# A change to a kernel

A Trainium2 kernel in raw Bass. Each change is traced through the code before it is run; then its result is given, and at the end why.

## The inputs

From the reference program:

~~~python
D_MODEL = 1024
BATCH = 1
SEQ = 512
DEPTH = 1
HEAD_DIM = 64
DIL_GROUPS = ((128, 1), (512, 4), (2048, 16))
DIL_HEADS_PER_GROUP = 4
N_DIL_HEADS = DIL_HEADS_PER_GROUP * len(DIL_GROUPS)
N_SB_HEADS = 8
DIL_WIDTH = N_DIL_HEADS * HEAD_DIM
DIL_OUT_WIDTH = DIL_HEADS_PER_GROUP * HEAD_DIM
SB_WIDTH = N_SB_HEADS * HEAD_DIM
D_FF = 4 * D_MODEL
BLOCK = 128
RMS_EPS = 1e-6
NEG_INF = -1e30
IN_COLS = 3 * DIL_WIDTH + 3 * SB_WIDTH + 2 * D_MODEL
SPLITS = (DIL_WIDTH, 2 * DIL_WIDTH, 3 * DIL_WIDTH,
          3 * DIL_WIDTH + SB_WIDTH, 3 * DIL_WIDTH + 2 * SB_WIDTH, 3 * DIL_WIDTH + 3 * SB_WIDTH,
          3 * DIL_WIDTH + 3 * SB_WIDTH + D_MODEL)
CHUNK = 64
N_META = 16
EPS = 1e-6
POOL_WIDTH = 512
POOL_GROUPS = 4
POOL_GROUP_DIM = POOL_WIDTH // POOL_GROUPS
POOL_WINDOWS = (2, 4, 8, 16)
GLA_HEADS = 4
GLA_DK = 64
GLA_DV = 128
GLA_KEY = GLA_HEADS * GLA_DK
GLA_VAL = GLA_HEADS * GLA_DV
GLA_GATE_RANK = 16
GLA_TAU = 16.0
D_FF_2 = 4 * D_MODEL
def setup_inputs(seed=0):
    out = dict(first_inputs(seed))
    for name, value in second_inputs(seed + 1).items():
        if name != "x":
            out[name + "_2"] = value
    return out
def setup_inputs(seed=0):
    import zlib
    import numpy as np
    out = dict(_drawn_inputs(seed))
    spreads = {}
    factors = {'norm_mix_g': 4.122,
     'b_gate': 8.0,
     'b_gate_2': 3.797,
     'gla_norm_2': 4.107,
     'norm_mlp_g': 4.287}
    for name, (base, spread) in spreads.items():
        noise = np.random.default_rng([zlib.crc32(name.encode()), seed]).standard_normal(out[name].shape)
        drawn = base * np.exp(spread * noise) if base else spread * noise
        out[name] = __import__('jax').numpy.asarray(drawn.astype(out[name].dtype))
    for name, factor in factors.items():
        out[name] = (out[name] * factor).astype(out[name].dtype)
    return out
~~~

## The kernel

This version passes the check below. Parts that the changes do not touch are left out, as marked.

~~~python
from contextlib import ExitStack
import concourse.bass as bass
from concourse import mybir
F32 = mybir.dt.float32
F32R = mybir.dt.float32r
I32 = mybir.dt.int32
BF16 = mybir.dt.bfloat16
U32 = mybir.dt.uint32
ALU = mybir.AluOpType
ACT = mybir.ActivationFunctionType
AX_X = mybir.AxisListType.X
P = 128
DM = 1024
KT = DM // P
S1 = 512
META = 16
S2 = META + S1
ONE, ALL, REAL = 1, 2, 3
HALF2 = S2 // 2
DH = 64
# ... lines 21 to 24 left out
EPS = 1.0e-6
# ... lines 26 to 29 left out
CH, NCH = 64, 9
PADL = NCH * CH
# ... lines 32 to 34 left out
LEVELS = (64, 32, 16, 8, 4, 2)
WINDOWS = (2, 4, 8, 16)
G_MLP, G_FIN, G_MIX2, G_FFN2, G_FIN2, B_GATE, B_GATE2, POOL_SC, GLA_G, G_MIX, NVEC = (
# ... lines 38 to 40 left out
T2_K, T2_LR, T2_Q, T2_A, T2_V, T2_R, T2_PM, T2_GY = (
    T2, T2 + 2, T2 + 3, T2 + 5, T2 + 9, T2 + 13, T2 + 17, T2 + 18)
T2_GB = T2_GY + 16
T2_GO = T2_GB + 8
# ... lines 45 to 49 left out
N2_POOL, N2_PM, N2_O, N2_M, N2_FFN = N2_MIX + 8, N2_MIX + 12, N2_MIX + 16, N2_MIX + 20, N2_MIX + 28
N2_HID = N2_FFN + 8
def staged(n):
    return n + 1 - sum(KT for n0 in (N_MIX, N_MLP, N2_MIX, N2_FFN) if n0 < n)
def make_loads():
    loads, t = [], 0
    def add(name, at, kt, slabs):
# ... lines 57 to 59 left out
    def wide(name, base, tiles, kt=KT):
# ... lines 61 to 97 left out
def make_between():
    between = {t: [] for t in range(T2, T2_MLP)}
    between[T2_LR + 1] += [("gate_up",)]
    between[T2_LR + 2] += [("decay",)]
    for g in range(4):
        between[T2_A + g + 2] += [("pool_split", g)]
        between[T2_V + g + 1] += [("v_rows", g)]
    units = 2 * (len(LEVELS) + 3)
    t = T2_A
    for y in range(units + 2):
        if y < units:
            between[t] += [("unit_d", y)]
        if 0 <= y - 1 < units:
            between[t] += [("unit_qk", y - 1)]
        if 0 <= y - 2 < units:
            between[t] += [("unit_mm", y - 2)]
        t += 1
        if t == T2_PM:
            t += 1
# ... lines 117 to 131 stand in the diff
    between = make_between()
    slab = {}
    for p, (_, _, kt, n, t) in enumerate(loads):
        for i in range(n):
            slab[t + i] = (p, i, kt, n)
    def weight_view(name, at, kt, cols):
        if name == "pool_mix":
            return d["w_pool_mix_2"][0].rearrange("g c e -> c g e")
        if name in ("mlp_out", "mlp_out_2"):
            c, i = at
# ... lines 142 to 148 left out
    with ctx:
        def sb(name, shape, dt=F32):
            return ctx.enter_context(nc.sbuf_tensor(name, shape, dt))
        def sem(name):
            return ctx.enter_context(nc.semaphore(name))
        X = sb("X", [P, KT, S2])
# ... lines 155 to 159 left out
        SQ = sb("SQ", [P, 2, META + S2])
        SS, RS = sb("SS", [P, S2]), sb("RS", [P, S2])
        ident, ones = sb("ident", [P, P]), sb("ones", [P, P])
        vecT = sb("vecT", [P, NVEC])
        halfb = sb("halfb", [P, 16])
        wgu = sb("wgu", [32, 256])
        stat = sb("stat", [P, 5, 16])
        ebe = sb("ebe", [P, 2, NCH])
        masks = sb("masks", [P, 6, CH])
# ... lines 169 to 171 left out
        ps = ctx.enter_context(nc.psum_tensor("ps", [P, 8, 512], F32))
        def region(at, *shape):
            n = 1
            for s in shape:
                n *= s
            assert at + n <= AR, (at, shape)
            v = arena[:, at:at + n]
            if len(shape) == 2:
                v = v.rearrange("p (a b) -> p a b", a=shape[0])
            return v
# ... lines 182 to 206 left out
        k2, q2 = region(0, 2, PADL), region(1152, 2, S1)
        bS = region(2176, 2, PADL)
        la = region(3328, 2, PADL)
        Kn = region(3328, 2, CH * 8)
        GB2 = region(0, 8, S1)
# ... lines 212 to 231 stand in the diff
        msq = region(10264, KT, META)
        RS1 = region(4480, S1)
        wsum = SQ
        Y = region(0, 8, S1)
        ON = region(4096, 4, DM)
# ... lines 237 to 239 left out
        r_tok = stat[:, 4, 0:4]
        params_in, gain_in = sem("params_in"), sem("gain_in")
        x_in = [sem(f"x_in{i}") for i in range(4)]
        w_landed = [sem("w_landed0"), sem("w_landed1")]
        w_first, xt_copied_act = sem("w_first"), sem("xt_copied_act")
        x_summed, x_diag = sem("x_summed"), sem("x_diag")
        hi_ready, lo_ready = sem("hi_ready"), sem("lo_ready")
        slab_done, evac_done = sem("slab_done"), sem("evac_done")
        f_ready, hi_split, act_ready = sem("f_ready"), sem("hi_split"), sem("act_ready")
        sq_ready, ss_done = sem("sq_ready"), sem("ss_done")
        stat_done, ms_ready, sqrt_ready, rstd_ready = (
            sem("stat_done"), sem("ms_ready"), sem("sqrt_ready"), sem("rstd_ready"))
        consts_ready, pool_step = sem("consts_ready"), sem("pool_step")
        di_ready, dist_step = sem("di_ready"), sem("dist_step")
        bias_ready = sem("bias_ready")
        gain_psum, gain_ready, late_scaled = sem("gain_psum"), sem("gain_ready"), sem("late_scaled")
        vec_psum, vec_ready, halfb_ready = sem("vec_psum"), sem("vec_ready"), sem("halfb_ready")
        xt_psum, xt_copied, meta_psum, meta_copied = (
            sem("xt_psum"), sem("xt_copied"), sem("meta_psum"), sem("meta_copied"))
        vtrans_done, vnat_copied = sem("vtrans_done"), sem("vnat_copied")
        gate_done = sem("gate_done")
        scores_done, logits_done, max_done, negmax_ready, probs_ready = (
            sem("scores_done"), sem("logits_done"), sem("max_done"), sem("negmax_ready"), sem("probs_ready"))
        pt_psum, pt_copied, pv_done, rden_done, o_norm = (
            sem("pt_psum"), sem("pt_copied"), sem("pv_done"), sem("rden_done"), sem("o_norm"))
        oT_psum, oa_hi, oa_ready = sem("oT_psum"), sem("oa_hi"), sem("oa_ready")
        sb_scores, sb_rest, sb_take, sb_scan, sb_probs = (
            sem("sb_scores"), sem("sb_rest"), sem("sb_take"), sem("sb_scan"), sem("sb_probs"))
        restart_ready, futureb_ready = sem("restart_ready"), sem("futureb_ready")
        sb_pt_psum, sb_pt_copied, sb_pv = sem("sb_pt_psum"), sem("sb_pt_copied"), sem("sb_pv")
        ob_hi, ob_ready = sem("ob_hi"), sem("ob_ready")
        gain2_ready, meta_sum, meta_hi, meta_split = (
            sem("gain2_ready"), sem("meta_sum"), sem("meta_hi"), sem("meta_split"))
        sq2_ready, ss2_done, sqrt1_ready, ms1_step = (
            sem("sq2_ready"), sem("ss2_done"), sem("sqrt1_ready"), sem("ms1_step"))
        x_normed = sem("x_normed")
        zeros2_ready = sem("zeros2_ready")
        gu_psum, u_ready, u_abs, u_exp, u_ln, la_ready, bs_ready, ebe_ready = (
            sem("gu_psum"), sem("u_ready"), sem("u_abs"), sem("u_exp"), sem("u_ln"), sem("la_ready"),
            sem("bs_ready"), sem("ebe_ready"))
        vr_psum, vr_copied = sem("vr_psum"), sem("vr_copied")
# ... lines 281 to 289 stand in the diff
            sem("y_ready"), sem("y_psum"), sem("y_copied"), sem("y_low"), sem("y_high"), sem("out_done"))
        def dense_psum(t, kind):
            if kind == ONE:
                return ps[:, t % 2, :]
            bank = 2 * ((t + 1) % 2)
# ... lines 295 to 303 stand in the diff
            return ps[:, bank:bank + 2, :].rearrange("p a b -> p (a b)")
        def width(kind):
            return S2 if kind == ALL else S1
        def raw_half(p_slot, half, kt, n):
            return raw[:, p_slot, 0:kt * n * P].rearrange("p (k n) -> p k n", k=kt)[
                :, :, half * P:(half + 1) * P]
        def raw_slab(t):
            p, half, kt, n = slab[t]
            return raw_half(p % 2, half, kt, n)
        def lr_slab(col):
            return w_slab(wh, T2_LR % 2, KT)[:, :, col:col + 16]
        def w_slab(w, slot, kt):
            return w[:, slot, 0:kt * P].rearrange("p (k n) -> p k n", k=kt)
# ... lines 317 to 334 left out
        def level_ref(y):
            l, j = y // 2, y % 2
            c0 = 1 if l < len(LEVELS) else 0
            b = LEVELS[l] if l < len(LEVELS) else CH
            at = b // 2 - 1 if l < len(LEVELS) else CH - 1
            v = bS[:, j, c0 * CH:(c0 + 8) * CH].rearrange("p (a b) -> p a b", b=b)
            return v, v[:, :, at:at + 1].to_broadcast([P, S1 // b, b]), b
        U_DIAG, U_END, U_START = 2 * len(LEVELS), 2 * len(LEVELS) + 2, 2 * len(LEVELS) + 4
# ... lines 343 to 348 left out
        def _(sp):
            def load_x(i):
                at = slice(i * 256, (i + 1) * 256)
# ... lines 352 to 364 left out
            def load(p):
                name, at, kt, n, t = loads[p]
# ... lines 367 to 371 left out
            def mlp_loads(which, w1, w2):
                t0, _, p0 = MLPS[which]
                with sp.Fori(0, CHUNKS - 1) as c:
                    for i in range(8):
                        sp.wait_ge(lo_ready, t0 + 16 * c + 2 * i - 2)
                        if i < 4:
                            src = w1[:, bass.ds(c * DM + i * 256, 256)]
                        else:
                            src = w2[bass.ds(c * DM, DM), (i - 4) * 256:(i - 3) * 256]
# ... lines 381 to 410 left out
        def _(pool):
# ... lines 412 to 422 left out
            for c in range(4):
                rows = slice(32 * c, 32 * c + 32)
# ... lines 425 to 506 left out
        def _(act):
            def convert(t):
                if t >= T_END:
                    return
                p, half, kt, n = slab[t]
# ... lines 512 to 524 left out
            def square(norm, m, kind):
# ... lines 526 to 528 left out
                src = X[:, m, S2 - width(kind):S2]
# ... lines 530 to 622 left out
            for a in range(4):
                if a >= 1:
                    act.wait_ge(x_summed, a)
                act.activation(SQ[:, :, :].rearrange("p a b -> p (a b)")[:, 0:DM], xnat[:, a, :], ACT.Square,
                               accum_out=stat[:, 4, 4 + a:5 + a]).then_inc(x_summed, 1)
# ... lines 628 to 646 left out
            def dil_exp(u):
# ... lines 648 to 650 left out
                for b in range(2):
                    x = 2 * u + b
                    act.activation(Lg[u % 2][:, b, 0:ncol], Lg[u % 2][:, b, 0:ncol], ACT.Exp,
                                   bias=stat[:, 1, x:x + 1], scale=0.125,
                                   accum_out=stat[:, 2, x:x + 1]).then_inc(probs_ready, 1)
            def dil_copy(u):
# ... lines 657 to 660 left out
                act.activation(PT[:, :, 0:c1 + 2 * P], ps[:, 4:6, 0:c1 + 2 * P], ACT.Copy).then_inc(pt_copied, 1)
            def oa_hi_copy(k):
                act.wait_ge(oT_psum, k + 1)
                act.activation(oa_view(Bh, 3 - k), oT_view, ACT.Copy).then_inc(oa_hi, 1)
# ... lines 665 to 692 left out
            def sb_copy(w):
# ... lines 694 to 697 left out
                act.activation(PTb[:, :, 0:nk], ps[:, 4:6, 0:nk], ACT.Copy).then_inc(sb_pt_copied, 1)
            def ob_hi_copy(k):
                n = 3 - k
                act.wait_ge(sb_pv, 4 * k + 4)
                act.activation(Bh[:, 2:6, n * P:(n + 1) * P],
                               ps[:, ob_bank(n), :].rearrange("p (a b) -> p a b", a=4), ACT.Copy).then_inc(ob_hi, 1)
# ... lines 704 to 721 left out
            act.preload_act_table(ACT.Sqrt)
# ... lines 723 to 725 left out
                feed(1, N_MLP + m, m, G_MLP, ONE, Bh, lambda: act.wait_ge(evac_done, T_OUT + m + 1))
            convert(T_MLP + 1)
            stats(1)
            mlp(ONE)
            def decay_exp():
# ... lines 731 to 737 stand in the diff
                    act.wait_ge(u_abs, j + 1)
                    act.activation(e, e, ACT.Exp, scale=-1.0).then_inc(u_exp, 1)
                    act.wait_ge(u_exp, j + 1)
                    act.activation(e, e, ACT.Ln, bias=1.0).then_inc(u_ln, 1)
                for j in range(2):
                    act.wait_ge(bs_ready, j + 1)
                    act.activation(ebe[:, j, :], bS[:, j, CH - 1:PADL:CH], ACT.Exp, scale=1.0 / TAU)\
                       .then_inc(ebe_ready, 1)
            def job(what):
                kind = what[0]
                if kind == "decay":
# ... lines 749 to 760 stand in the diff
                    if l == U_DIAG // 2:
                        return
                    x = exp_no(y)
                    e = Ed[:, x % 2, :]
                    if y < U_START:
# ... lines 766 to 769 left out
                    else:
                        act.wait_ge(qk_ready, y - 2 + 1)
                        act.activation(e, bS[:, j, CH:], ACT.Exp, scale=1.0 / TAU).then_inc(d_exp, 1)
                elif kind == "unit_mm":
                    y = what[1]
# ... lines 775 to 793 stand in the diff
                    split(n, Ah[:, h, 0:S1], F[:, n % 2, 0:S1])
                elif kind == "pool_split":
                    g = what[1]
                    n = N2_POOL + g
                    split(n, Ah[:, g, 0:S1], F[:, n % 2, 0:S1])
            def evac(t):
# ... lines 800 to 803 left out
                elif T2_R <= t < T2_PM:
# ... lines 805 to 808 left out
                    act.activation(G2[:, i % 2, :], sr[:, i, :], ACT.Tanh, scale=0.5).then_inc(silu_tanh, 1)
# ... lines 810 to 813 left out
                elif T2_GO <= t < T2_OUT:
                    n = N2_M + t - T2_GO
                    if t == T2_GO:
                        act.wait_ge(slab_done, T2_GO)
                    split(n, Bh[:, t - T2_GO, 0:S1], F[:, n % 2, 0:S1])
            for t in range(T2, T2_OUT):
                if t > T2:
                    convert(t + 1)
                if t == T2:
                    act.wait_ge(ms_ready, 3)
                    act.activation(RS[:, :], RS[:, :], ACT.Sqrt).then_inc(sqrt_ready, 1)
                    act.activation(RS1, RS1, ACT.Sqrt).then_inc(sqrt1_ready, 1)
# ... lines 826 to 837 left out
            act.activation(r_tok, r_tok, ACT.Sqrt).then_inc(sqrt_ready, 1)
# ... lines 839 to 844 left out
        def _(dve):
# ... lines 846 to 856 left out
            def split(n, lo, src, hi):
                dve.wait_ge(hi_split, n + 1)
                dve.tensor_tensor(lo, src, hi, ALU.subtract).then_inc(act_ready, 1)
            def add_square(norm, m, kind):
# ... lines 861 to 864 left out
                dve.tensor_tensor(SS[:, 0:w], SS[:, 0:w], SQ[:, f % 2, 0:w], ALU.add).then_inc(ss_done, 1)
# ... lines 866 to 1003 left out
            def qkv_a(t, src):
# ... lines 1005 to 1007 left out
                dst = qa[:, i, :] if i < 6 else ka[:, i - 6, :] if i < 12 else vt[:, i % 2, :]
# ... lines 1009 to 1021 left out
            for t in range(T_QKV_A + 3, T_GATE_A + 1):
                dve.wait_ge(slab_done, t)
                dst, src = qkv_a(t - 1, dense_psum(t - 1, ONE))
# ... lines 1025 to 1123 left out
            for m in range(KT):
# ... lines 1125 to 1131 left out
                dve.tensor_tensor(f, f, GA[:, m, :], ALU.add).then_inc(f_ready, 1)
# ... lines 1133 to 1144 left out
            def first_stats():
                dve.wait_ge(stat_done, 3)
                dve.tensor_scalar(RS1, ps[:, 7, :], 1.0 / DM, EPS, ALU.mult, ALU.add).then_inc(ms1_step, 1)
                dve.wait_ge(ms1_step, 1)
                dve.tensor_scalar(RS[:, META:S2], RS1, EPS, None, ALU.mult).then_inc(ms1_step, 1)
# ... lines 1150 to 1155 left out
                dve.reciprocal(RS[:, :], RS[:, :]).then_inc(rstd_ready, 1)
                dve.wait_ge(rstd_ready, 3)
            def residual(m):
                if m == 0:
                    dve.wait_ge(sqrt1_ready, 1)
                    dve.reciprocal(RS1, RS1).then_inc(ms1_step, 1)
# ... lines 1162 to 1168 left out
            def silu(i):
                dve.wait_ge(silu_tanh, i + 1)
                dve.scalar_tensor_tensor(out=sr[:, i, :], in0=G2[:, i % 2, :], scalar=1.0, in1=sr[:, i, :],
                                         op0=ALU.add, op1=ALU.mult).then_inc(silu_done, 1)
            def evac(t):
# ... lines 1174 to 1177 left out
                elif t < T2_A:
                    dve.wait_ge(slab_done, t + 1)
                    dve.scalar_tensor_tensor(out=q2[:, t - T2_Q, :], in0=dense_psum(t, REAL), scalar=0.125,
                                             in1=RS[:, META:S2], op0=ALU.mult, op1=ALU.mult).then_inc(evac_done, 1)
# ... lines 1182 to 1190 left out
                elif t == T2_PM:
                    dve.wait_ge(slab_done, t + 1)
                    for g in range(4):
                        n = N2_PM + g
                        dve.wait_ge(act_ready, n - 1)
                        dve.tensor_scalar(F[:, n % 2, 0:S1], pool_bank(g), vecT[:, POOL_SC + g:POOL_SC + g + 1], None,
                                          ALU.mult).then_inc(f_ready, 1)
                        if g >= 1:
                            mixed_lo(g - 1)
                    dve.wait_ge(f_ready, staged(N2_PM + 3))
# ... lines 1201 to 1203 left out
                elif t < T2_GB:
                    i = t - T2_GY
                    if i == 0:
                        dve.wait_ge(silu_done, 4)
                    if i % 4 < 2:
                        scaled(t, G2[:, i % 2, :], REAL)
# ... lines 1210 to 1216 stand in the diff
                elif t < T2_OUT:
                    m = t - T2_GO
                    n = N2_M + m
                    f, g = F[:, n % 2, 0:S1], G2[:, m % 2, :]
                    gated(t, 24 + m, GB2[:, m, :], g, REAL)
# ... lines 1222 to 1224 left out
                    dve.tensor_tensor(f, ma[:, m, :], g, ALU.add).then_inc(f_ready, 1)
            def job(what):
                kind = what[0]
                if kind == "gate_up":
                    for j in range(2):
                        dve.wait_ge(gu_psum, j + 1)
                        dve.tensor_scalar(tokens(UU[:, j, :], 2), ps[:, 4 + 2 * j:6 + 2 * j, 0:HALF2],
                                          vecT[:, B_GATE2 + j:B_GATE2 + j + 1], None, ALU.add).then_inc(u_ready, 1)
# ... lines 1233 to 1241 left out
                elif kind == "unit_d":
# ... lines 1243 to 1247 left out
                    if x >= 2:
                        dve.wait_ge(qk_ready, (y - 2 if y < U_DIAG else y - 4) + 1)
                    dve.tensor_tensor(Ed[:, x % 2, :].rearrange("p (a b) -> p a b", b=b), v, ref, ALU.subtract)\
                       .then_inc(d_ready, 1)
                elif kind == "unit_qk":
                    y = what[1]
                    l, j = y // 2, y % 2
                    if l == U_DIAG // 2:
                        dve.sem_inc(qk_ready, 1)
# ... lines 1257 to 1260 left out
                    if y < U_DIAG:
# ... lines 1262 to 1264 left out
                        dve.tensor_tensor(Kp[:, j, :], k2[:, j, CH:], e, ALU.mult).then_inc(qk_ready, 1)
                    elif y < U_START:
                        dve.wait_ge(mm_done, U_DIAG - 2 + j + 1)
                        dve.tensor_tensor(Kp[:, j, :], k2[:, j, 0:8 * CH], e, ALU.mult).then_inc(qk_ready, 1)
                    else:
                        dve.tensor_tensor(Qs[:, j, :], q2[:, j, :], e, ALU.mult).then_inc(qk_ready, 1)
                    dve.wait_ge(qk_ready, y + 1)
                elif kind == "unit_mm":
                    y = what[1]
                    l, j = y // 2, y % 2
# ... lines 1275 to 1289 stand in the diff
                    dve.wait_ge(ebe_ready, 2)
# ... lines 1291 to 1297 stand in the diff
                        else:
                            ins = dve.scalar_tensor_tensor(out=dst, in0=st[:, j, (c - 1) * P:c * P],
                                                           scalar=ebe[:, j, c:c + 1], in1=kv,
# ... lines 1301 to 1331 stand in the diff
                    w = WINDOWS[g]
                    n = N2_POOL + g
                    f = F[:, n % 2, 0:S1]
                    dve.wait_ge(win_done, (g + 1) * (g + 2) // 2)
                    dve.scalar_tensor_tensor(out=f, in0=wsum[:, g % 2, META:S2], scalar=1.0 / w,
                                             in1=apad[:, g % 2, META:], op0=ALU.mult, op1=ALU.subtract)\
                       .then_inc(f_ready, 1)
# ... lines 1339 to 1371 left out
            dve.tensor_scalar(r_tok, ps[:, 7, 0:4], 1.0 / DM, EPS, ALU.mult, ALU.add).then_inc(ms_ready, 1)
            dve.wait_ge(sqrt_ready, 5)
            dve.reciprocal(r_tok, r_tok).then_inc(rstd_ready, 1)
# ... lines 1375 to 1380 left out
        def _(pe):
# ... lines 1382 to 1511 left out
            def dil_scores(u):
# ... lines 1513 to 1515 left out
                for b in range(2):
                    rows = slice(DH * b, DH * b + DH)
                    pe.matmul(ps[:, 2 + b, 0:c1], qa[rows, jp, n * P:(n + 1) * P],
                              ka[rows, jp, (n + 1 - nb) * P:(n + 1) * P], start=True, stop=True)
                for g in (1, 2):
                    i, col = 2 * g + jp, c1 + (g - 1) * w
                    for c in range(4):
                        for b in range(2):
                            rows = slice(DH * b, DH * b + DH)
# ... lines 1525 to 1542 left out
            def dil_pv(u):
# ... lines 1544 to 1549 left out
                for b in range(2):
                    j = 2 * jp + b
                    for i in range(nb):
                        pe.matmul(ps[:, 7, j * DH:(j + 1) * DH], PT[:, b, i * P:(i + 1) * P],
                                  Vna[:, n + 1 - nb + i, j * DH:(j + 1) * DH], start=(i == 0), stop=False,
                                  skip_group_check=True)
                    for g in (1, 2):
                        head, col = 4 * g + j, c1 + (g - 1) * P
                        for c in range(4):
                            mm = pe.matmul(ps[32 * c:32 * c + 32, 7, j * DH:(j + 1) * DH],
                                           PT[0:w, b, col + 32 * c:col + 32 * c + 32],
                                           Vna[0:w, c, head * DH:(head + 1) * DH], start=False, stop=(g == 2),
                                           skip_group_check=True)
# ... lines 1563 to 1592 left out
            def sb_scores_mm(w):
# ... lines 1594 to 1598 left out
                for b in range(2):
                    rows = slice(DH * b, DH * b + DH)
# ... lines 1601 to 1658 left out
            def first_stats():
                pe.wait_ge(ss_done, 16)
                pe.matmul(ps[:, 7, :], ones[:, :], SS[:, 0:S1], start=True, stop=True)
                pe.wait_ge(ss2_done, 8)
                pe.matmul(ps[:, 6, :], ones[:, :], SS2[:, META:S2], start=True, stop=True)
                pe.matmul(ps[:, 5, 0:META], ones[:, :], SS2[:, 0:META], start=True, stop=True).then_inc(stat_done, 1)
            pe.wait_ge(meta_split, 1)
            slab_with_stats(T2, (Bh, Bl), ALL, split_ready(N2_MIX), first_stats)
            def job(what):
                kind = what[0]
                if kind == "gate_up":
                    pe.wait_ge(evac_done, T2_LR + 1)
                    pe.wait_ge(ms_ready, 3)
                    for j in range(2):
                        for half in range(2):
                            mm = pe.matmul(ps[:, 4 + 2 * j + half, 0:HALF2], wgu[:, j * P:(j + 1) * P],
                                           lr[0:32, half * HALF2:(half + 1) * HALF2], start=True, stop=True)
# ... lines 1676 to 1697 stand in the diff
                    l, j = y // 2, y % 2
# ... lines 1699 to 1767 stand in the diff
                        for i, (a, b) in enumerate(((h, Ah), (h, Al), (l, Ah))):
                            mm = pe.matmul(pool_bank(g), a[:, g, :], b[:, g, 0:S1], start=(i == 0), stop=(i == 2))
                    mm.then_inc(slab_done, 1)
                elif T2_GY <= t < T2_GB and (t - T2_GY) % 4 >= 2:
                    full_slab(t, Ah, Al, 4, REAL, split_ready(N2_PM))
                elif T2_GO <= t:
                    full_slab(t, Ah, Al, 0, REAL, split_ready(N2_O))
                elif t == T2_LR:
                    slab_start(t)
                    for k in range(KT):
                        for b in (Bh, Bl):
                            for half in range(2):
                                mm = pe.matmul(dense_psum(t, ALL)[:, half, :], w_slab(wh, t % 2, KT)[:, k, :],
                                               b[:, k, half * HALF2:(half + 1) * HALF2],
# ... lines 1782 to 1816 left out
~~~

## The check

Each version is built for the chip and then run in the instruction-level simulator with its race detector on. The run must end, and the outputs must be finite and agree with the reference within bounds. A version can fail by a data race, a semaphore race, a deadlock, NaN or inf, wrong values, a read of memory that it has not written, or a refusal by the build. The simulator fills memory that was never written with NaN and refuses most reads of bytes that still belong to an earlier tile.

## Change 1, to the kernel above

~~~diff
--- before.py
+++ after.py
@@ -117,15 +117,13 @@
     assert t <= T2_GY + 8
     between[T2_GY + 8] += [("kv", 0)]
     between[T2_GY + 9] += [("kv", 1)]
-    t = T2_GY + 13
     for j in range(2):
-        at = t + 4 * j
-        between[at] += [("o_mm", j, 0)]
-        between[at + 1] += [("o_mm", j, 1)]
-        between[at + 2] += [("o_stat", 2 * j), ("o_stat", 2 * j + 1)]
-        between[at + 3] += [("o_norm", 2 * j)]
-        between[at + 5] += [("o_norm", 2 * j + 1)]
-    assert t + 9 < T2_GO
+        t = T2_GY + 11 + 4 * j
+        between[t] += [("o_mm", j)]
+        between[t + 1] += [("o_sq", j)]
+        between[t + 2] += [("o_scale", j)]
+        between[t + 3] += [("o_norm", 2 * j)]
+        between[t + 5] += [("o_norm", 2 * j + 1)]
     return between
 def build(nc, d):
     loads, first_mlp, second_mlp = make_loads()
@@ -212,20 +210,18 @@
         Ed = region(4480, 2, S1)
         Qp, Kp = region(5504, 2, S1), region(6528, 2, S1)
         st = region(4480, 2, 8 * P)
-        osb = region(6528, 2, S1)
-        osb2 = region(3328, 2, S1)
+        On, osq = region(6528, 2, S1), region(3328, 8, P)
         sc = region(7552, 2, S1)
-        Vn = region(8576, 2, NCH * P)
-        Qs = region(10880, 2, S1)
-        sr = region(11904, 4, S1)
-        apad = region(11904, 2, S2)
-        G2 = region(13952, 2, S1)
-        reset = region(13952, PADL)
-        UU = region(14976, 2, S2)
-        E2 = region(16032, S2)
-        lr = region(16560, S2)
-        v2 = region(17088, 4, PADL)
-        ma = region(14976, 8, S1)
+        Vn = region(8576, 5, 4 * P)
+        Qs = region(11136, 2, S1)
+        sr = region(12160, 4, S1)
+        apad = region(12160, 2, S2)
+        G2 = region(14208, 2, S1)
+        reset = region(14208, PADL)
+        UU = region(15232, 2, S2)
+        E2 = lr = region(16288, S2)
+        v2 = region(16816, 4, PADL)
+        ma = region(15232, 8, S1)
         SQ2, SS2 = region(8576, 2, S1), region(9600, S2)
         gain2 = region(10128, KT)
         meta2 = region(10136, KT, META)
@@ -281,9 +277,9 @@
         d_ready, d_abs, d_exp, qk_ready, mm_done, sc_done = (
             sem("d_ready"), sem("d_abs"), sem("d_exp"), sem("qk_ready"), sem("mm_done"), sem("sc_done"))
         kn_psum, kn_copied, kv_psum, st_done = sem("kn_psum"), sem("kn_copied"), sem("kv_psum"), sem("st_done")
-        o_psum, o_copied, o_sq, o_stat, o_ms, o_sqrt, o_rstd, o_scaled = (
-            sem("o_psum"), sem("o_copied"), sem("o_sq"), sem("o_stat"), sem("o_ms"), sem("o_sqrt"),
-            sem("o_rstd"), sem("o_scaled"))
+        o_step, o_sq, o_ms, o_sqrt, o_rstd, o_copied, o_turned = (
+            sem("o_step"), sem("o_sq"), sem("o_ms"), sem("o_sqrt"), sem("o_rstd"), sem("o_copied"),
+            sem("o_turned"))
         win_done = sem("win_done")
         silu_tanh, silu_done = sem("silu_tanh"), sem("silu_done")
         y_ready, y_psum, y_copied, y_low, y_high, out_done = (
@@ -295,9 +291,11 @@
             if kind == REAL:
                 return ps[:, bank, :]
             return ps[:, bank:bank + 2, 0:HALF2]
+        def parity_rows(r):
+            return slice(CH - CH * r, 2 * CH - CH * r)
         def pool_bank(g):
             slot = 2 * ((T2_PM + 1) % 2)
-            return ps[:, (slot, slot + 1, 5, 7)[g], :]
+            return ps[:, (slot, slot + 1, 6, 7)[g], :]
         def tokens(ap, kind):
             return ap.rearrange("p (a b) -> p a b", a=2) if kind == ALL else ap
         def flat(bank):
@@ -731,7 +729,7 @@
                 act.preload_act_table_set(EXP_LN_SET)
                 for j in range(2):
                     u, e = UU[:, j, :], E2
-                    act.wait_ge(u_ready, j + 1)
+                    act.wait_ge(u_ready, 2)
                     if j == 1:
                         act.wait_ge(la_ready, 1)
                     act.activation(e, u, ACT.Abs).then_inc(u_abs, 1)
@@ -749,12 +747,13 @@
                     decay_exp()
                 elif kind == "v_rows":
                     h = what[1]
-                    for g, (c0, nc_) in enumerate(((0, 4), (4, 4), (8, 1))):
-                        act.wait_ge(vr_psum, 3 * h + g + 1)
-                        beta = 64 * (h % 2)
-                        act.activation(Vn[beta:beta + 64, h // 2, c0 * P:(c0 + nc_) * P],
-                                       ps[beta:beta + 64, 5 + 2 * ((3 * h + g) % 2), 0:nc_ * P], ACT.Copy)\
-                           .then_inc(vr_copied, 1)
+                    act.wait_ge(vr_psum, h + 1)
+                    act.activation(Vn[:, 0:4, h * P:(h + 1) * P],
+                                   ps[:, 6 + h % 2, :].rearrange("p (m d) -> p m d", m=4), ACT.Copy)\
+                       .then_inc(vr_copied, 1)
+                    if h == 3:
+                        act.wait_ge(vr_psum, 5)
+                        act.activation(Vn[0:CH, 4, :], ps[0:CH, 6, :], ACT.Copy).then_inc(vr_copied, 1)
                 elif kind == "unit_d":
                     y = what[1]
                     l, j = y // 2, y % 2
@@ -775,19 +774,21 @@
                     if U_END <= y < U_START:
                         j = y - U_END
                         act.wait_ge(kn_psum, j + 1)
-                        act.activation(Kn[:, j, :], ps[:, 4 + 2 * j, :], ACT.Copy).then_inc(kn_copied, 1)
-                elif kind == "o_mm":
-                    j, piece = what[1:]
-                    if piece == 0:
-                        return
-                    act.wait_ge(o_copied, j + 1)
-                    if j >= 1:
-                        act.wait_ge(o_stat, 2 * j)
-                    act.activation(osb2, osb, ACT.Square).then_inc(o_sq, 1)
-                elif kind == "o_stat":
-                    h = what[1]
-                    act.wait_ge(o_ms, h + 1)
-                    act.activation(SQ[:, h % 2, 0:S1], SQ[:, h % 2, 0:S1], ACT.Sqrt).then_inc(o_sqrt, 1)
+                        act.activation(Kn[:, j, :], ps[:, 6 + j, :], ACT.Copy).then_inc(kn_copied, 1)
+                elif kind == "o_sq":
+                    j = what[1]
+                    act.wait_ge(o_step, 8 * j + 8)
+                    if j == 1:
+                        act.wait_ge(o_sq, 8)
+                    for x in range(8):
+                        hh, r, i = x // 4, x // 2 % 2, x % 2
+                        act.activation(osq[:, x, :], ps[:, 4 + 2 * hh + r, i * P:(i + 1) * P], ACT.Square,
+                                       accum_out=stat[:, 0, 8 * j + x:8 * j + x + 1]).then_inc(o_sq, 1)
+                elif kind == "o_scale":
+                    j = what[1]
+                    act.wait_ge(o_ms, j + 1)
+                    r = stat[:, 1, 8 * j:8 * j + 8]
+                    act.activation(r, r, ACT.Sqrt).then_inc(o_sqrt, 1)
                 elif kind == "o_norm":
                     h = what[1]
                     n = N2_O + h
@@ -1210,7 +1211,7 @@
                     else:
                         m = i // 4 * 2 + i % 2
                         if m == 0:
-                            dve.wait_ge(vr_psum, 12)
+                            dve.wait_ge(vr_psum, 5)
                         gated(t, 16 + m, G2[:, i % 2, :], ma[:, m, :], REAL)
                 elif t < T2_GO:
                     scaled(t, GB2[:, t - T2_GB, :], REAL)
@@ -1275,15 +1276,16 @@
                     if y >= U_END:
                         return
                     dve.wait_ge(mm_done, y + 1)
-                    src = ps[:, 4 + 2 * j, :]
+                    src = ps[:, 4:6, 0:4 * CH]
+                    dst = sc[:, j, :].rearrange("p (h x) -> p h x", h=2)
                     if l == 0:
-                        dve.tensor_copy(sc[:, j, :], src).then_inc(sc_done, 1)
+                        dve.tensor_copy(dst, src).then_inc(sc_done, 1)
                     else:
                         dve.wait_ge(sc_done, y - 1)
                         dve.copy_predicated(
-                            sc[:, j, :].rearrange("p (a b) -> p a b", b=CH),
-                            masks[:, l - 1, :].bitcast(U32).unsqueeze(1).to_broadcast([P, NCH - 1, CH]),
-                            src.rearrange("p (a b) -> p a b", b=CH)).then_inc(sc_done, 1)
+                            dst.rearrange("p h (a b) -> p h a b", b=CH),
+                            masks[:, l - 1, :].bitcast(U32).unsqueeze(1).unsqueeze(1).to_broadcast([P, 2, 4, CH]),
+                            src.rearrange("p h (a b) -> p h a b", b=CH)).then_inc(sc_done, 1)
                 elif kind == "kv":
                     j = what[1]
                     dve.wait_ge(kv_psum, j + 1)
@@ -1291,7 +1293,7 @@
                     if j == 0:
                         dve.wait_ge(kn_psum, 2)
                     for c in range(8):
-                        kv = flat(4 + 2 * j)[:, c * P:(c + 1) * P]
+                        kv = ps[:, 4 + 2 * j + c % 2, c // 2 * P:(c // 2 + 1) * P]
                         dst = st[:, j, c * P:(c + 1) * P]
                         if c == 0:
                             ins = dve.tensor_copy(dst, kv)
@@ -1301,31 +1303,35 @@
                                                            op0=ALU.mult, op1=ALU.add)
                         ins.then_inc(st_done, 1)
                         dve.wait_ge(st_done, 8 * j + c + 1)
-                elif kind == "o_mm":
-                    j, piece = what[1:]
-                    if piece == 0:
-                        return
-                    dve.wait_ge(o_psum, j + 1)
-                    if j >= 1:
-                        dve.wait_ge(f_ready, staged(N2_O + 2 * j - 1))
-                    dve.tensor_copy(osb, ps[:, 4:6, :]).then_inc(o_copied, 1)
-                elif kind == "o_stat":
-                    h = what[1]
-                    dve.wait_ge(o_stat, h + 1)
-                    dve.tensor_scalar(SQ[:, h % 2, 0:S1], ps[:, 6 + h % 2, :], 4.0 / P, 4.0 * EPS, ALU.mult, ALU.add)\
+                elif kind == "o_scale":
+                    j = what[1]
+                    r = stat[:, 1, 8 * j:8 * j + 8]
+                    dve.wait_ge(o_sq, 8 * j + 8)
+                    dve.tensor_scalar(r, stat[:, 0, 8 * j:8 * j + 8], 4.0 / P, 4.0 * EPS, ALU.mult, ALU.add)\
                        .then_inc(o_ms, 1)
+                    dve.wait_ge(o_sqrt, j + 1)
+                    dve.reciprocal(r, r).then_inc(o_rstd, 1)
+                    dve.wait_ge(o_rstd, j + 1)
+                    if j == 1:
+                        dve.wait_ge(o_turned, 2)
+                    for hh in range(2):
+                        dve.tensor_tensor(On[:, hh, :].rearrange("p (r i d) -> p r i d", r=2, i=2),
+                                          ps[:, 4 + 2 * hh:6 + 2 * hh, 0:2 * P].rearrange("p r (i d) -> p r i d", i=2),
+                                          r[:, 4 * hh:4 * hh + 4].rearrange("p (r i) -> p r i", r=2).unsqueeze(3)
+                                          .to_broadcast([P, 2, 2, P]), ALU.mult).then_inc(o_copied, 1)
                 elif kind == "o_norm":
                     h = what[1]
-                    o, r = osb[:, h % 2, :], SQ[:, h % 2, 0:S1]
-                    dve.wait_ge(o_sqrt, h + 1)
-                    dve.reciprocal(r, r).then_inc(o_rstd, 1)
-                    dve.wait_ge(o_rstd, h + 1)
-                    dve.tensor_tensor(o, o, r, ALU.mult).then_inc(o_scaled, 1)
-                    dve.wait_ge(o_scaled, h + 1)
+                    dve.wait_ge(o_turned, h + 1)
                     n = N2_O + h
                     f = F[:, n % 2, 0:S1]
-                    dve.scalar_tensor_tensor(out=f, in0=o, scalar=vecT[:, GLA_G + h:GLA_G + h + 1],
-                                             in1=sr[:, h, :], op0=ALU.mult, op1=ALU.mult).then_inc(f_ready, 1)
+                    for q in range(2):
+                        half = slice(q * 4 * CH, (q + 1) * 4 * CH)
+                        ins = dve.scalar_tensor_tensor(
+                            out=f[:, half].rearrange("p (e t) -> p e t", e=4),
+                            in0=ps[:, 1 + 2 * (h % 2), :].rearrange("p (e q t) -> p q e t", e=4, q=2)[:, q],
+                            scalar=vecT[:, GLA_G + h:GLA_G + h + 1],
+                            in1=sr[:, h, half].rearrange("p (e t) -> p e t", e=4), op0=ALU.mult, op1=ALU.mult)
+                    ins.then_inc(f_ready, 1)
                     split(n, Al[:, h, 0:S1], f, Ah[:, h, 0:S1])
                 elif kind == "pool_split":
                     g = what[1]
@@ -1676,22 +1682,18 @@
                         mm.then_inc(gu_psum, 1)
                 elif kind == "v_rows":
                     h = what[1]
-                    beta = 64 * (h % 2)
                     pe.wait_ge(evac_done, T2_V + h + 1)
-                    for g, (c0, nc_) in enumerate(((0, 4), (4, 4), (8, 1))):
-                        x = 3 * h + g
-                        if x >= 2:
-                            pe.wait_ge(vr_copied, x - 1)
-                        else:
-                            pe.wait_ge(u_ready, 2)
-                        for i in range(nc_):
-                            c = c0 + i
-                            dst = ps[beta:beta + 64, 5 + 2 * (x % 2), i * P:(i + 1) * P]
-                            v = v2[:, h, c * CH:(c + 1) * CH]
-                            if beta == 0:
-                                mm = pe.transpose(dst, v, ident[:, :])
-                            else:
-                                mm = pe.matmul(dst, v, ident[:, :], start=True, stop=True)
+                    if h >= 2:
+                        pe.wait_ge(vr_copied, h - 1)
+                    else:
+                        pe.wait_ge(u_ready, 2)
+                    for m in range(4):
+                        mm = pe.transpose(ps[:, 6 + h % 2, m * P:(m + 1) * P], v2[:, h, m * P:(m + 1) * P], ident[:, :])
+                    mm.then_inc(vr_psum, 1)
+                    if h == 3:
+                        pe.wait_ge(vr_copied, 3)
+                        for g in range(4):
+                            mm = pe.transpose(ps[0:CH, 6, g * P:(g + 1) * P], v2[:, g, 4 * P:PADL], ident[:, :])
                         mm.then_inc(vr_psum, 1)
                 elif kind == "unit_mm":
                     y = what[1]
@@ -1699,69 +1701,80 @@
                     if y >= U_START:
                         return
                     pe.wait_ge(qk_ready, y + 1)
-                    if y >= 2:
-                        pe.wait_ge(sc_done, min(y - 1, U_END))
+                    if y >= 1:
+                        pe.wait_ge(sc_done, min(y, U_END))
                     if y < U_END:
                         Q, K = (Qp, Kp) if l < U_DIAG // 2 else (q2, k2)
                         k0 = 0 if l < U_DIAG // 2 else CH
                         for c in range(8):
+                            i, r = c // 2, c % 2
                             for hh in range(2):
                                 b = 64 * hh
-                                mm = pe.matmul(ps[b:b + 64, 4 + 2 * j, c * CH:(c + 1) * CH],
+                                mm = pe.matmul(ps[parity_rows(r), 4 + hh, i * CH:(i + 1) * CH],
                                                K[b:b + 64, j, k0 + c * CH:k0 + (c + 1) * CH],
                                                Q[b:b + 64, j, c * CH:(c + 1) * CH], start=True, stop=True)
                         mm.then_inc(mm_done, 1)
                     else:
-                        pe.wait_ge(sc_done, U_END)
-                        for c in range(8):
-                            for hh in range(2):
-                                b = 64 * hh
-                                mm = pe.matmul(ps[b:b + 64, 4 + 2 * j, c * CH:(c + 1) * CH],
-                                               Kp[b:b + 64, j, c * CH:(c + 1) * CH], ident[b:b + 64, b:b + 64],
-                                               start=True, stop=True)
+                        for m in range(4):
+                            mm = pe.transpose(ps[:, 6 + j, m * P:(m + 1) * P], Kp[:, j, m * P:(m + 1) * P], ident[:, :])
                         mm.then_inc(kn_psum, 1)
                 elif kind == "kv":
                     j = what[1]
                     pe.wait_ge(kn_copied, 2)
-                    pe.wait_ge(vr_copied, 12)
+                    pe.wait_ge(vr_copied, 5)
                     for c in range(8):
+                        i, rows = c // 2, slice(CH * (c % 2), CH * (c % 2) + CH)
                         for hh in range(2):
                             b = 64 * hh
-                            mm = pe.matmul(ps[b:b + 64, 4 + 2 * j + c // 4, (c % 4) * P:(c % 4 + 1) * P],
-                                           Kn[b:b + 64, j, c * CH:(c + 1) * CH],
-                                           Vn[b:b + 64, j, c * P:(c + 1) * P], start=True, stop=True)
+                            mm = pe.matmul(ps[b:b + 64, 4 + 2 * j + c % 2, i * P:(i + 1) * P],
+                                           Kn[rows, j, i * P + b:i * P + b + 64],
+                                           Vn[rows, i, (2 * j + hh) * P:(2 * j + hh + 1) * P], start=True, stop=True)
                     mm.then_inc(kv_psum, 1)
                 elif kind == "o_mm":
-                    j, piece = what[1:]
-                    if piece == 0:
-                        if j == 0:
-                            pe.wait_ge(st_done, 16)
-                            pe.wait_ge(qk_ready, U_START + 2)
-                        else:
-                            pe.wait_ge(o_copied, j)
-                    for c in range(1 + 4 * piece, 5 + 4 * piece):
-                        at = slice((c - 1) * CH, c * CH)
+                    j = what[1]
+                    if j == 0:
+                        pe.wait_ge(st_done, 16)
+                        pe.wait_ge(qk_ready, U_START + 2)
+                    else:
+                        pe.wait_ge(o_copied, 2)
+                    for i in range(2):
+                        quads = [(4 * q + 2 * i + r, q, r) for r in range(2) for q in range(2)]
+                        for hh in range(2):
+                            h = 2 * j + hh
+                            if i == 1:
+                                pe.wait_ge(o_step, 8 * j + 3 + hh)
+                            for c, q, r in quads:
+                                rows = parity_rows(r)
+                                mm = pe.matmul(ps[CH * q:CH * q + CH, 4 + 2 * hh + r, i * P:(i + 1) * P],
+                                               sc[rows, j, hh * 4 * CH + c // 2 * CH:hh * 4 * CH + (c // 2 + 1) * CH],
+                                               Vn[rows, (c + 1) // 2, h * P:(h + 1) * P],
+                                               start=True, stop=False, skip_group_check=True)
+                            mm.then_inc(o_step, 1)
                         for hh in range(2):
                             b = 64 * hh
-                            pe.matmul(ps[:, 4 + hh, at], Vn[b:b + 64, j, c * P:(c + 1) * P], sc[b:b + 64, j, at],
-                                      start=True, stop=False, skip_group_check=True)
-                        for hh in range(2):
-                            b = 64 * hh
-                            mm = pe.matmul(ps[:, 4 + hh, at], st[b:b + 64, j, (c - 1) * P:c * P],
-                                           Qs[b:b + 64, j, at], start=False, stop=True, skip_group_check=True)
-                    if piece == 1:
-                        mm.then_inc(o_psum, 1)
-                elif kind == "o_stat":
-                    h = what[1]
-                    pe.wait_ge(o_sq, h // 2 + 1)
-                    if h >= 2:
-                        pe.wait_ge(o_ms, h - 1)
-                    pe.matmul(ps[:, 6 + h % 2, :], ones[:, :], osb2[:, h % 2, :], start=True, stop=True)\
-                      .then_inc(o_stat, 1)
+                            pe.wait_ge(o_step, 8 * j + 4 * i + 1 + hh)
+                            for c, q, r in quads:
+                                mm = pe.matmul(ps[CH * q:CH * q + CH, 4 + 2 * hh + r, i * P:(i + 1) * P],
+                                               Qs[b:b + 64, j, c * CH:(c + 1) * CH],
+                                               st[b:b + 64, j, c * P:(c + 1) * P],
+                                               start=False, stop=True, skip_group_check=True)
+                            mm.then_inc(o_step, 1)
+                elif kind == "o_scale":
+                    j = what[1]
+                    if j == 1:
+                        pe.wait_ge(f_ready, staged(N2_O + 1))
+                    for hh in range(2):
+                        pe.wait_ge(o_copied, 2 * j + hh + 1)
+                        for r in range(2):
+                            for i in range(2):
+                                e = 2 * i + r
+                                mm = pe.transpose(ps[:, 1 + 2 * hh, e * P:(e + 1) * P],
+                                                  On[:, hh, (2 * r + i) * P:(2 * r + i + 1) * P], ident[:, :])
+                        mm.then_inc(o_turned, 1)
             for t in range(T2, T2_OUT):
                 if t == T2_PM:
                     slab_start(t)
-                    pe.wait_ge(vr_copied, 12)
+                    pe.wait_ge(vr_copied, 5)
                     h, l = w_slab(wh, t % 2, 4), w_slab(wl, t % 2, 4)
                     for g in range(4):
                         pe.wait_ge(act_ready, N2_POOL + g + 1)
~~~

### Trace

1. The hunks, in order.
- `make_between`: `o_mm` loses its piece index. `o_sq` and `o_scale` are new, in slots T2_GY+11..+20.
- Regions: `Vn` becomes 5x512. `Qs`, `sr`, `G2`, `UU`, `lr` and `v2` move, `E2` and `lr` share bytes, and `On` and `osq` are new.
- Semaphores: eight o_* names become seven.
- `pool_bank`: bank 5 becomes 6. `parity_rows` is added.
- ACT: `u_ready` threshold, `v_rows`, Kn copy from banks 6+j, `o_sq`, `o_scale`.
- DVE: `vr_psum` 5, score copies from banks 4:6, kv order, `o_scale`, `o_norm`.
- PE: `v_rows`, scores, Kn, kv, `o_mm`, `o_scale`, and the `T2_PM` wait.

2. Regions in columns. Vn is 8576+2560=11136, Qs ends 12160, sr 14208, G2 15232, UU 15232+1056=16288, lr 16816, v2 16816+2304=19120, ma 15232+4096=19328. The old v2 ended at 19392, so the largest of these ends shrinks. Does Vn's growth hit SS2, gain2, meta2 or msq? Those end at 10392 and already lay under the old Vn. First-block users of the moved bytes, and the zero fills, are in lines left out.

3. E2 over lr: can ACT's Abs overwrite lr while PE reads it? `act.wait_ge(u_ready, 2)` needs both DVE adds, each behind `gu_psum` j+1, so both gate matmuls have completed. That closes.

4. v_rows. h=0,1 go to banks 6,7 after `u_ready` 2. h=2 waits `vr_copied` 1 (bank 6 copied), h=3 waits 2 (bank 7 copied). The tail waits 3, the third copy, from bank 6. The counts are four copies plus one, so 5 in `kv`, `T2_PM` and the DVE wait agree. The tail turns [128,64] into [64,128] for four heads, 512 columns, matching `Vn[0:CH, 4, :]`. Are rows 64..127 of Vn's fifth block read? Only c=7 gives (c+1)//2=4, with `parity_rows(1)` = 0..64. Those rows stay unread.

5. Scores. Chunk c of the real tokens is padded chunk c+1: for c=0 rows 64..128 of block 0, for c=1 rows 0..64 of block 1, for c=7 rows 0..64 of block 4. The output rows use the same parity. Bank 4+hh takes only row tile 64*hh, so the warning about different row tiles in one bank is met. Each matmul starts alone and nothing accumulates. Both j now share banks 4,5: PE waits `sc_done` y before unit y (y=1 waits 1, y=13 waits 13). DVE's unit y-1 stands in an earlier slot, so no cycle. The copy takes `ps[:, 4:6, 0:256]`, exactly the written columns, into sc at hh*256 + c//2*64 + t. The predicated copy has three free dims [2,4,64] on each operand. An operand holds up to four step/count pairs, and only one input is in PSUM besides the SBUF mask. The mask previously served both 64-row halves as two heads, so it must already be per-chunk on each half.

6. Pool banks. Scores use 4,5, so pool takes 6,7, last used by v_rows; `vr_copied` 5 guards them. The next writer is Kn's transpose at y=14. It waits `qk_ready` 15, which DVE gives after its `T2_PM` evac and that evac's `f_ready` wait. Closed.

7. Kn and kv. Transposing Kp by 128 columns gives token rows, with columns b..b+64 for head hh. Chunk c uses rows 64*(c%2), block c//2, in both Kn and Vn. Output bank 4+2j+c%2 separates the two row tiles. Banks 4,5 are free because PE waited `sc_done` 14, and 6,7 by `kn_copied` 2. DVE reads bank 4+2j+c%2, column c//2*P: c=0 bank 4 column 0, c=5 bank 5 column 256, c=7 bank 5 column 384. These match for j=0.

8. o_mm: could a later start destroy a partial sum, or two row tiles meet in one bank? For j=0, i=0 the score products write columns 0:128 in banks 4..7, rows 64q, stepping `o_step` to 1 and 2. State products wait 1 and 2, step to 3 and 4. The i=1 starts wait 3 and 4, clear bits over each bank's quadrants, and write 128:256; the finished 0:128 data stays. The last state products wait 5 and 6, giving 8. Within one (bank, quadrant) only one start falls between a start and its addition. Every change from row tile parity to row tile 64*hh crosses a wait on the completed matmul. For j=1 base 8 repeats, after `o_copied` 2, which follows `o_sq` 8, so ACT's reads have ended. The chunks c=4q+2i+r cover 0..7 once. State `st[c*P]` holds chunks 0..c, right for padded chunk c+1.

9. Statistics. x=4hh+2r+i indexes stat columns 8j..8j+7, up to 15 of 16. The sum over 128 free columns per token is the old column sum by ones, with the same 4/P and 4*EPS. osq overlies Kn; `o_step` 8 follows the kv matmuls. For j=1 `act.wait_ge(o_sq, 8)` orders the reuse. GB2[6] and [7] overlie osq but are written at T2_GY+23 and +24, after DVE's `o_sq` 16. DVE's multiply waits `o_rstd` j+1 for its broadcast operand, and only one input is in PSUM. On overlies Kp, whose readers ended at `kn_psum` 2, waited for in kv.

10. Same-slot waits. DVE `o_scale` issues `o_ms`, then waits `o_sqrt`; ACT waits only `o_ms` and had done `o_sq` a slot earlier. PE waits `o_copied`, and DVE waits `o_turned` one slot later. At j=1 (slot +17) PE waits `staged(N2_O + 1)`, given at +16. DVE's `o_turned` 2 is met at +13. No cycle is visible, though the hidden weight waits are not traced.

11. o_norm layout. Banks 1 and 3: REAL dense tiles use only 0 and 2, and earlier pool or ALL uses were drained. On column block 2r+i lands at e=2i+r, with partition 64q+t becoming the column offset. Viewing "(e q t)" at q yields f column 256q+64e+t = 64(4q+e)+t, which is chunk c. sr uses the same half. Does the first half's write lack a signal? Only the second op carries `f_ready`, but the Trainium skill's tensor-engine page states that VectorE is strict FIFO, and its VectorE page says that the next op starts once the pipe empties, or earlier if it is not held. ACT's read of the first half therefore rests on the second's completion. The detector's model of it is not visible, a small risk.

12. Weighing. No certain fault was met. The riskiest access is the two-row-tile accumulation in banks 4..7, closed by `pe.wait_ge(o_step, 8 * j + 4 * i + 1 + hh)` and its partner `8 * j + 3 + hh`. Residual doubt lies in hidden early users of the moved regions and the single increment over two DVE writes. The forecast is a pass.

Verdict before the run: it passes the check (chance of passing: 82 in 100).

### Result

The version passed the check.

## Why change 1 passed

A near version failed with a data race:

~~~text
PsumBankConflict: PSUM bank conflict (core 0): PE WRITE(ps) and the earlier PE WRITE(ps) both use PSUM bank 4, partitions 0-31, and nothing orders them: the earlier instruction is PE instruction #4828 and engine PE is only synchronized with PE instructions through #4803. PSUM collision: two Tensor Engine matmuls from different row tiles (stationary operands at SBUF partitions 64 and 0, tiling mode 64x64) write the same PSUM bank quadrant (partitions 0-63 and 0-63) without ordering. The PE array runs different row tiles of one tiling mode concurrently; on trn2 this is NRT error 1004 (PSUM_COLLISION) at 4 or more fp32 columns per matmul and silently wrong sums at 1-2 columns.
[cut]
~~~

From that version to this one (the hunks that bear on the fault; 2 others are left out):

~~~diff
--- before.py
+++ after.py
@@ -1742,18 +1742,22 @@
                         for hh in range(2):
                             h = 2 * j + hh
+                            if i == 1:
+                                pe.wait_ge(o_step, 8 * j + 3 + hh)
                             for c, q, r in quads:
                                 rows = parity_rows(r)
-                                pe.matmul(ps[CH * q:CH * q + CH, 4 + 2 * hh + r, i * P:(i + 1) * P],
-                                          sc[rows, j, hh * 4 * CH + c // 2 * CH:hh * 4 * CH + (c // 2 + 1) * CH],
-                                          Vn[rows, (c + 1) // 2, h * P:(h + 1) * P],
-                                          start=True, stop=False, skip_group_check=True)
-                        for c, q, r in quads:
-                            for hh in range(2):
-                                b = 64 * hh
+                                mm = pe.matmul(ps[CH * q:CH * q + CH, 4 + 2 * hh + r, i * P:(i + 1) * P],
+                                               sc[rows, j, hh * 4 * CH + c // 2 * CH:hh * 4 * CH + (c // 2 + 1) * CH],
+                                               Vn[rows, (c + 1) // 2, h * P:(h + 1) * P],
+                                               start=True, stop=False, skip_group_check=True)
+                            mm.then_inc(o_step, 1)
+                        for hh in range(2):
+                            b = 64 * hh
+                            pe.wait_ge(o_step, 8 * j + 4 * i + 1 + hh)
+                            for c, q, r in quads:
                                 mm = pe.matmul(ps[CH * q:CH * q + CH, 4 + 2 * hh + r, i * P:(i + 1) * P],
                                                Qs[b:b + 64, j, c * CH:(c + 1) * CH],
                                                st[b:b + 64, j, c * P:(c + 1) * P],
                                                start=False, stop=True, skip_group_check=True)
-                    mm.then_inc(o_psum, 1)
+                            mm.then_inc(o_step, 1)
                 elif kind == "o_scale":
                     j = what[1]
~~~

The riskiest place is `o_mm`. Score products take their row tile from `parity_rows(r)`, state products from `b = 64 * hh`, and both write bank `4 + 2 * hh + r`. The tiles differ in bank 4 (hh=0, r=0: 64, then 0) and bank 7 (hh=1, r=1: 0, then 64). In banks 5 and 6 they agree.

Two waits separate the writers. `pe.wait_ge(o_step, 8 * j + 4 * i + 1 + hh)` holds state products until that head's scores have completed. `pe.wait_ge(o_step, 8 * j + 3 + hh)` holds the i=1 scores until the i=0 state products are done. Each increment sits on the group's last matmul, and the tensor-engine page says that matmuls complete in program order.

The near version had neither wait, only `mm.then_inc(o_psum, 1)` at the end. Its message names bank 4, output partitions 0-63 and stationary partitions 64 and 0, which fits q=0, r=0, hh=0. It is likely a score and a state product, though the message does not give the source lines or say which of the two boundaries it met.

The rule comes from the message and the PSUM page: different row tiles of one tiling mode must not write one bank quadrant unordered. Before the change, score and state products both used `b = 64 * hh` into bank `4 + hh`, one row tile per bank.

The trace in hindsight. The forecast was right. Step 8 decided it, by following `o_step` across each change of row tile. Its words "only one start falls between a start and its addition" are false: none falls there, since each bank and quadrant gets one start per i and its addition comes before the next i. Step 12's "two-row-tile accumulation in banks 4..7" is false: only banks 4 and 7 change row tile; bank 5 stays at 0 and bank 6 at 64.

Steps 2 and 10 left hidden early users and weight waits open; the run settles them for the simulator. Step 11 leaned on the pipe emptying, which the VectorE page calls not a data-visibility fence. The checker accepted the single increment over two writes; the chip was not run.

To carry over. When a matmul group mixes operands from different SBUF partition halves into one PSUM bank, list the row tile and tiling mode of each product per bank quadrant and require a wait on a completed matmul or an explicit drain at every change of row tile within one tiling mode, including the return to the first tile for the next column block.
